# A change to a kernel

A Trainium2 kernel in raw Bass. Each change is traced through the code before it is run; then its result is given, and at the end why.

## The inputs

From the reference program:

~~~python
D_MODEL = 2048
BATCH = 1
SEQ = 256
DEPTH = 1
N_META = 16
BLOCK_Q = 128
D_MIX = D_MODEL
D_ATTN = D_MIX // 2
D_CONV = D_MIX - D_ATTN
ATTN_HEAD_DIM = 128
N_ATTN_HEADS = D_ATTN // ATTN_HEAD_DIM
CONV_GROUP_DIM = 128
N_CONV_GROUPS = D_CONV // CONV_GROUP_DIM
GROUP_DIM = 128
N_GROUPS = D_MIX // GROUP_DIM
CONV_WIDTH = 3
D_FF = -(-8 * D_MODEL // (3 * 256)) * 256
D_IN = 3 * D_ATTN + 3 * D_CONV + N_ATTN_HEADS
EPS = 1e-6
NEG = -1e30
HEAD_DIM = 128
ATTN_WIDTH = D_MODEL // 2
ATTN_HEADS = ATTN_WIDTH // HEAD_DIM
POOL_WIDTH = D_MODEL // 2
POOL_WINDOWS = (2, 4, 8, 16)
POOL_GROUPS = len(POOL_WINDOWS)
POOL_GROUP_WIDTH = POOL_WIDTH // POOL_GROUPS
DILATED_PATTERNS = ((128, 1), (512, 4), (2048, 16))
SUB_BLOCK = 128
D_FF_2 = 4 * D_MODEL
ROPE_THETA = 10000.0
LN_EPS = 1e-5
DEEPNORM_ALPHA = (2.0 * DEPTH) ** 0.25
DEEPNORM_BETA = (8.0 * DEPTH) ** -0.25
IN_WIDTH = 3 * ATTN_WIDTH + POOL_WIDTH + 2 * D_MODEL
_drawn_inputs = setup_inputs
def setup_inputs(seed=0):
    out = dict(first_inputs(seed))
    for name, value in second_inputs(seed + 1).items():
        if name != "x":
            out[name + "_2"] = value
    return out
def setup_inputs(seed=0):
    import zlib
    import numpy as np
    out = dict(_drawn_inputs(seed))
    spreads = {}
    factors = {'out_gain': 3.715,
     'norm_ffn': 5.068,
     'final_norm': 2.877,
     'pool_scale_2': 4.137,
     'ln_mix_b_2': 2.691,
     'ln_ff_b_2': 2.769}
    for name, (base, spread) in spreads.items():
        noise = np.random.default_rng([zlib.crc32(name.encode()), seed]).standard_normal(out[name].shape)
        drawn = base * np.exp(spread * noise) if base else spread * noise
        out[name] = __import__('jax').numpy.asarray(drawn.astype(out[name].dtype))
    for name, factor in factors.items():
        out[name] = (out[name] * factor).astype(out[name].dtype)
    return out
~~~

## The kernel

This version passes the check below. Parts that the changes do not touch are left out, as marked.

~~~python
from contextlib import ExitStack
import numpy as np
import concourse.bass as bass
from concourse import mybir
F32 = mybir.dt.float32
F32R = mybir.dt.float32r
I32 = mybir.dt.int32
ALU = mybir.AluOpType
ACT = mybir.ActivationFunctionType
AX_X = mybir.AxisListType.X
P = 128
D = 2048
KT = D // P
SEQ = 256
META = 16
TOK = META + SEQ
HEADS = 8
# ... lines 18 to 20 left out
RMS_EPS = 1e-6
# ... lines 22 to 30 left out
HEAD_STEPS = 16
# ... lines 32 to 84 left out
        for step in range(len(self.steps)):
            for t in self.finish.get(step, ()):
                t.tau = step
def make_plan():
# ... lines 89 to 134 left out
    for gi, n in enumerate(GROUPS2):
        for b in range(n // BLOCK):
            plan.block("ff1", "w_ff1", base // BLOCK + b, range(4 * b, 4 * b + 4), u16, "b", "pair" if gi else "affine",
                       group=gi)
        for b in range(4):
            last = gi == len(GROUPS2) - 1 and b == 3
            plan.block("ff2", "w_ff2", b, range(4 * b, 4 * b + 4), n // UNIT_K, "a", "pair", tail=3 * last,
# ... lines 142 to 144 left out
class Lane:
    def __init__(self, eng):
        self.e, self.passed = eng, {}
    def wait_ge(self, sem, value):
        if value > self.passed.get(id(sem), 0):
            self.e.wait_ge(sem, value)
            self.passed[id(sem)] = value
def two_blocks(nc, w, tokens, params, consts, mask1, mask2, positions, out):
# ... lines 153 to 156 left out
    with ExitStack() as ctx:
        def sb(name, shape, dt=F32):
            return ctx.enter_context(nc.sbuf_tensor(name, shape, dt))
        def sem(name):
            return ctx.enter_context(nc.semaphore(name))
        ROW, PLACE = SEQ + 2, 48
        TAIL = slice(96, P)
        h = sb("h", [P, KT, TOK])
        a_op = sb("a_op", [P, KT, 2, TOK], F32R)
        a_late = a_op[:, :, :, :].rearrange("p k i t -> p (k i t)").rearrange("p (m c) -> p m c", m=KT // 2)
        b_op = sb("b_op", [P, KT // 2, 4 * TOK], F32R)
        raw = sb("raw", [P, RAW, UNIT])
        w_hi = sb("w_hi", [P, SPLIT, UNIT], F32R)
        w_lo = sb("w_lo", [P, SPLIT, UNIT], F32R)
        q = sb("q", [P, HEADS, SEQ])
        k = sb("k", [P, HEADS, TOK])
        v = sb("v", [P, 3, HEADS * P])
        ytile = sb("ytile", [P, KT, SEQ])
        probs = sb("probs", [P, 2, SEQ + TOK])
        probs_t = sb("probs_t", [P, 2 * SEQ])
        con = sb("con", [P, N_CONST])
        masks = sb("masks", [P, 2 * (P + SEQ)])
        par = sb("par", [P, N_PARAMS])
        ones = sb("ones", [P, P])
        row = sb("row", [P, TOK])
        shift = sb("shift", [P, SEQ])
        turn_tab = sb("turn_tab", [P, 2 * SEQ])
        probs_t2 = turn_tab[:, TOK:TOK + P]
        cosr, sinr = turn_tab[:, 0:SEQ], turn_tab[:, SEQ:2 * SEQ]
        acc = sb("acc", [P, TOK])
        acc2 = sb("acc2", [P, SEQ])
        csum = turn_tab[H8, 0:TOK]
# ... lines 189 to 200 stand in the diff
        side_bank = [ctx.enter_context(nc.psum_tensor(f"side_bank{i}", [P, 512], F32)) for i in range(2)]
        def part(op, kt, i, n=SEQ):
            at = PLACE + ROW * (2 * (kt % 2) + i)
# ... lines 204 to 239 left out
        rms_summed, rms_step, rms_spread, row_ready = (sem("rms_summed"), sem("rms_step"), sem("rms_spread"),
                                                       sem("row_ready"))
        q_scaled, v_turned, v_moved = sem("q_scaled"), sem("v_turned"), sem("v_moved")
        forget_step, c_turned, c_ready = sem("forget_step"), sem("c_turned"), sem("c_ready")
        rows_zeroed, pick_ready, tails_zeroed = sem("rows_zeroed"), sem("pick_ready"), sem("tails_zeroed")
        scored, masked, maxed, exped, normed_p = (sem("scored"), sem("masked"), sem("maxed"), sem("exped"),
                                                  sem("normed_p"))
# ... lines 247 to 254 stand in the diff
        h_normed, v2_scaled, v2_turned, v2_moved = sem("h_normed"), sem("v2_scaled"), sem("v2_turned"), sem("v2_moved")
        scored2, masked2, maxed2, exped2, normed_p2 = (sem("scored2"), sem("masked2"), sem("maxed2"), sem("exped2"),
                                                       sem("normed_p2"))
# ... lines 258 to 312 left out
        CONV0, GU0, V20, U0, BR2, FF0 = (start_of["conv", 0], start_of["gu", 0], start_of["v2", 0], start_of["u", 0],
# ... lines 314 to 317 left out
        def head_at(step, first):
            hd, rest = divmod(step - first, HEAD_STEPS)
            return hd if rest == 0 and 0 <= hd < HEADS else None
        def tiles_at(step, part, *stages):
            for t in finish.get(step - max(0, part - 1), ()):
                if t.stage in stages and t.stage != "pool":
                    yield t
        square_step = {hd: CONV0 + 25 + HEAD_STEPS * hd for hd in range(HEADS)}
        square_step |= {HEADS + j: conv_tile["gate_b", j].tau + (7 if j == 7 else 6) for j in range(8)}
        square_order = sorted(square_step, key=lambda g: (square_step[g], g))
        square_no = {g: i for i, g in enumerate(square_order)}
        square_at = {}
        for g in square_order:
            square_at.setdefault(square_step[g], []).append(g)
        group_calls = [(CONV0 + HEAD_STEPS * 4 + 13, (0, 1, 2, 3)),
                       (conv_tile["gate_b", 3].tau + 13, (8, 9, 10, 11)),
                       (CONV0 + HEAD_STEPS * HEADS + 18, (4, 5, 6, 7)),
                       (conv_tile["gate_b", 7].tau + 13, (12, 13, 14, 15))]
        y1_order = [g for _, groups in group_calls for g in groups]
        y1_no = {g: i for i, g in enumerate(y1_order)}
        pair_at = {}
        pair_base = [0, 2, 4, 6]
        for c, (at, groups) in enumerate(group_calls):
            for x in range(0, len(groups), 2):
                pair_at[at + 4 + x * 2] = (c, pair_base[c] + x // 2, x, groups[x:x + 2])
# ... lines 343 to 369 left out
        side_of, side_release = {}, []
        def sync_program(eng):
# ... lines 372 to 403 left out
            while loaded[0] < len(plan.stream):
                if loaded[0] == gu_units[14]:
                    s.wait_ge(rms_spread, 2)
# ... lines 407 to 418 left out
        def tensor_program(eng):
# ... lines 420 to 427 left out
            def wait_operand(blk, kt):
# ... lines 429 to 431 left out
                elif stage == "out":
                    t_.wait_ge(y1_split, max(y1_no[x] for x in range(kt + 1)) + 1)
# ... lines 434 to 468 left out
            def first_unit(blk):
                for kt in range(UNIT_K):
# ... lines 471 to 476 left out
                    for x, tile in enumerate(blk.tiles):
                        at = kt * BLOCK * P + x * P
                        to = bank_of(tile)[:, 0:TOK]
# ... lines 480 to 484 left out
            def forget_product(blk):
                tile, slot = blk.tiles[0], split_no[blk.units[0]] % SPLIT
                to = bank_of(tile)[0:32 + HEADS, 0:TOK]
# ... lines 488 to 494 left out
            def product_step(blk, units, x):
                tile = blk.tiles[x]
                bank = bank_of(tile)
                cols = "pair" if blk.stage == "conv" and tile.j[0] == "gate_b" else blk.cols
                width = len(blk.tiles) * P
                final = units[-1] == blk.units[-1]
                for u in units:
# ... lines 502 to 504 left out
                    for i, kt in enumerate(ku):
# ... lines 506 to 520 left out
                        else:
                            to = bank[:, 0:n_col]
# ... lines 523 to 543 left out
            def rms(step):
                for r, (at, gap) in enumerate(RMS_AT):
# ... lines 546 to 556 left out
                    if step == at + 4 * gap + (r == 0):
# ... lines 558 to 560 left out
                        for i, s in enumerate(RMS_STARTS[r]):
                            s -= RMS_FROM[r]
                            diag = work[6 + i // 2][:, i % 2 * P:(i % 2 + 1) * P]
                            mm = t_.e.matmul(bank[:, s:s + P], ones[:, :], diag, start=True, stop=True)
                        mm.then_inc(rms_spread)
            def first_mixer(step):
                if step == FORGET + 24:
                    bank = take_side("forget", 0, c_ready, 1)
                    t_.wait_ge(forget_step, 10)
# ... lines 570 to 574 left out
                for tile in tiles_at(step, 3, "v"):
# ... lines 576 to 580 left out
                    for n in range(2):
                        t_.e.transpose(bank[:, n * P:(n + 1) * P], src[:, n * P:(n + 1) * P], ident)
                    t_.e.transpose(bank[:, 2 * P:3 * P], src[:, TOK - P:TOK], ident).then_inc(v_turned)
                if (hd := head_at(step, CONV0)) is not None:
                    bank = take_side("scores", hd, masked, 2 * hd + 2)
                    sel = pick[:, hd:hd + 1].to_broadcast([P, P])
                    t_.wait_ge(q_scaled, hd + 1)
                    t_.wait_ge(k_scaled, hd + 1)
                    t_.wait_ge(forget_step, 11)
# ... lines 590 to 595 left out
                if (hd := head_at(step, CONV0 + 14)) is not None:
                    pr = probs[:, hd % 2, :]
                    for kt in range(2):
                        bank = take_side("probs", (hd, kt), p_moved, 3 * hd + 2 + kt)
                        t_.wait_ge(normed_p, 3 * hd + 3)
                        for i in range(2):
                            mm = t_.e.transpose(bank[:, i * P:(i + 1) * P],
                                                pr[:, i * SEQ + kt * P:i * SEQ + (kt + 1) * P], ident)
                        if kt == 0:
                            mm = t_.e.transpose(bank[:, SEQ:SEQ + P], pr[:, 2 * SEQ + META - P:2 * SEQ + META], ident)
                        mm.then_inc(p_turned)
                if (hd := head_at(step, CONV0 + 23)) is not None:
                    bank = take_side("values", hd, y_attn, hd + 1)
                    hs = slice(hd * P, (hd + 1) * P)
                    t_.wait_ge(p_moved, 3 * hd + 3)
                    t_.wait_ge(v_moved, 2 * hd + 2)
                    t_.e.matmul(bank[:, 0:SEQ], v[:, 0, hs], probs_t[:, 0:SEQ], start=True, stop=False,
                                skip_group_check=True)
                    t_.wait_ge(tails_zeroed, 2)
                    t_.e.matmul(bank[:, P:SEQ], v[:, 2, hs], probs_t2[:, :], start=False, stop=False,
                                skip_group_check=True)
                    t_.e.matmul(bank[:, 0:SEQ], v[:, 1, hs], probs_t[:, SEQ:2 * SEQ], start=False, stop=True,
                                skip_group_check=True).then_inc(attended)
# ... lines 619 to 636 stand in the diff
                    hd = tile.j
                    bank = take_side("v2", hd, v2_moved, hd + 1)
                    t_.wait_ge(v2_scaled, hd + 1)
                    for n in range(2):
                        mm = t_.e.transpose(bank[:, n * P:(n + 1) * P], work[hd % 4][:, n * P:(n + 1) * P], ident)
# ... lines 642 to 649 left out
                if (hd := head_at(step, HEADS2 + 16)) is not None:
                    bank = take_side("probs2", hd, p_moved2, hd + 1)
                    t_.wait_ge(normed_p2, 5 * hd + 5)
                    for a in (0, P, 2 * P):
                        mm = t_.e.transpose(bank[:, a:a + P], probs[:, hd % 2, a:a + P], ident)
                    mm.then_inc(p_turned2)
                if (hd := head_at(step, HEADS2 + 25)) is not None:
                    bank = take_side("values2", hd, attn2_split, hd + 1)
                    hs = slice(hd * P, (hd + 1) * P)
# ... lines 659 to 664 left out
            def layer_norm(step):
                for l in range(2):
                    if step == LN_MEAN_AT[l]:
# ... lines 668 to 670 left out
                        t_.e.matmul(bank[:, 0:SEQ], ones[:, :], acc[:, REAL], start=True, stop=True).then_inc(ln_mean)
# ... lines 672 to 675 left out
                    if step == at:
# ... lines 677 to 680 left out
                        for i in range(2):
                            s = META + i * P
                            t_.e.matmul(bank[:, i:i + 1], acc[:, s:s + P], ones[:, 0:1], start=True, stop=False)
                            t_.e.matmul(bank[:, i:i + 1], h[:, KT - 1, s:s + P], ones[:, 0:1], start=False, stop=True)
                        last = work[(KT - 1) % 3]
                        for i in range(2):
                            t_.e.matmul(bank[:, 2 + i:3 + i], acc2[:, i * P:(i + 1) * P], ones[:, 0:1],
# ... lines 688 to 730 left out
            def end_centring(step):
# ... lines 732 to 742 left out
                if step == LAST + 3:
                    less_mean(0)
                    tiles(1)
                    to = take_side("end_row", 0, row_ready, 5)
# ... lines 747 to 772 left out
        def scalar_program(eng):
            a = Lane(eng)
            def split_hi(m):
# ... lines 776 to 779 left out
                a.e.copy(w_hi[:, m % SPLIT, :], raw[:, u % RAW, :]).then_inc(hi_split)
# ... lines 781 to 792 left out
            def copy_half(tile, y):
                a.wait_ge(tile_done, tile.n + 1)
                a.e.copy(y, bank_of(tile)[:, SEQ:2 * SEQ]).then_inc(half_copied)
            def rms(step):
                for r, (at, gap) in enumerate(RMS_AT):
                    n = len(RMS_STARTS[r])
                    if step == at + gap:
                        a.wait_ge(rms_step, rms_base[r] + 2)
                        a.e.activation(tiny[:, 1, 0:n], tiny[:, 2, 0:n], ACT.Sqrt).then_inc(rms_step)
                    if step == at + 4 * gap + (r == 0):
                        a.wait_ge(rms_spread, r + 1)
# ... lines 804 to 808 left out
                        a.e.copy(row[:, RMS_FROM[r]:TOK],
                                 side_of["rms_spread", r][:, 0:TOK - RMS_FROM[r]]).then_inc(row_ready)
            def first_mixer(step):
                e1 = work[5][H8, :]
                if step == FORGET + 2:
                    a.wait_ge(forget_step, 3)
                    a.e.activation(e1, work[4][H8, :], ACT.Abs).then_inc(forget_step)
                if step == FORGET + 4:
                    a.wait_ge(forget_step, 4)
                    a.e.activation(e1, e1, ACT.Exp, scale=-1.0).then_inc(forget_step)
                if step == FORGET + 8:
                    a.wait_ge(forget_step, 5)
                    a.e.activation(e1, e1, ACT.Ln, bias=1.0).then_inc(forget_step)
                if step == FORGET + 25:
                    a.wait_ge(c_turned, 1)
                    a.e.copy(cq[:, :, :], side_of["forget", 0][:, 0:16].rearrange("p (i h) -> p i h", i=2)).then_inc(c_ready)
                for tile in tiles_at(step, 3, "v"):
                    hd = tile.j
                    bank = side_of["v", hd]
                    a.wait_ge(v_turned, hd + 1)
                    a.e.copy(v[:, 0:2, hd * P:(hd + 1) * P],
                             bank[:, 0:2 * P].rearrange("p (n d) -> p n d", d=P)).then_inc(v_moved)
                    a.wait_ge(tails_zeroed, 2)
                    a.e.copy(v[TAIL, 2, hd * P:(hd + 1) * P], bank[TAIL, 2 * P:3 * P]).then_inc(v_moved)
                if (hd := head_at(step, CONV0 + 3)) is not None:
# ... lines 834 to 838 left out
                if (hd := head_at(step, CONV0 + 15)) is not None:
                    a.wait_ge(attended, hd)
                    for kt in range(2):
                        bank = side_of["probs", (hd, kt)]
# ... lines 843 to 847 left out
                        a.e.copy(probs_t[:, kt * SEQ:(kt + 1) * SEQ], bank[:, 0:SEQ]).then_inc(p_moved)
                if (hd := head_at(step, CONV0 + 24)) is not None:
                    a.wait_ge(attended, hd + 1)
                    a.e.copy(ytile[:, hd, :], side_of["values", hd][:, 0:SEQ]).then_inc(y_attn)
                for g in square_at.get(step, ()):
                    i = square_no[g]
                    if g < HEADS:
                        a.wait_ge(y_attn, g + 1)
                    else:
                        a.wait_ge(y_conv, g - HEADS + 1)
# ... lines 858 to 870 stand in the diff
                                       scale=p_col("out_gain", g)).then_inc(y1_hi)
            def norm_operand(step):
                for r, stage, group, gain in ((1, "out", 0, "norm_ffn"), (2, "down", 3, "final_norm")):
                    for tile in tiles_at(step, 2, stage):
                        if tile.block.group == group:
                            j = tile.j
                            a.wait_ge(bank_free, freed(tile))
                            if j == 0:
                                a.wait_ge(rms_summed, r)
                                if r == 1:
                                    a.wait_ge(y_summed, KT)
                                a.e.activation(acc[:, REAL], h[:, j, REAL], ACT.Square).then_inc(h_squared)
                            else:
# ... lines 884 to 887 left out
                                a.e.activation(square_buf[j % 2][:, :], h[:, j, REAL], ACT.Square).then_inc(h_squared)
# ... lines 889 to 895 left out
            def gated(step):
                for tile in tiles_at(step, 3, "gu"):
                    what, slot = tile.j
                    if what == "up":
# ... lines 900 to 903 left out
                        a.e.copy(part(b_op, slot, 0), work[2 * (slot % 2) + 1][:, 0:SEQ]).then_inc(hidden_hi)
# ... lines 905 to 920 left out
            def second_mixer(step):
# ... lines 922 to 926 left out
                if (hd := head_at(step, HEADS2 + 17)) is not None:
                    a.wait_ge(p_turned2, hd + 1)
                    a.wait_ge(attended2, hd)
                    a.e.copy(probs_t[:, 0:3 * P], side_of["probs2", hd][:, 0:3 * P]).then_inc(p_moved2)
                if (hd := head_at(step, HEADS2 + 26)) is not None:
                    a.wait_ge(attended2, hd + 1)
                    a.wait_ge(tile_done, last_tile["down", 3].n + 1)
                    a.e.copy(part(b_op, hd, 0), side_of["values2", hd][:, 0:SEQ]).then_inc(attn2_hi)
                for tile in tiles_at(step, 8, "v2"):
                    hd = tile.j
                    a.wait_ge(v2_turned, hd + 1)
                    a.e.copy(v[:, 0:2, hd * P:(hd + 1) * P],
                             side_of["v2", hd][:, 0:2 * P].rearrange("p (n d) -> p n d", d=P)).then_inc(v2_moved)
# ... lines 940 to 947 left out
                for tile in tiles_at(step, 1, "k2", "q2"):
# ... lines 949 to 953 left out
                    a.e.copy(o[0:64, 0:SEQ], y[64:128, 0:SEQ]).then_inc(rope_swapped)
                    a.e.copy(o[64:128, 0:SEQ], y[0:64, 0:SEQ]).then_inc(rope_swapped)
                for tile in tiles_at(step, 3, "bp"):
                    if tile.j >= 8:
                        a.wait_ge(merged, tile.j + 1)
                        a.e.copy(part(a_late, tile.j, 0), work[4 + tile.j % 4][:, 0:SEQ]).then_inc(merged_hi)
                if 0 <= step - BR2 < 8:
# ... lines 961 to 963 left out
                    a.e.copy(part(a_late, j, 0), q[:, j, :]).then_inc(merged_hi)
            def layer_norm(step):
                if step == AFFINE:
                    a.wait_ge(params_landed, 16)
                    a.wait_ge(tile_done, last_tile["out", 0].n + 1)
                    for x, name in enumerate(("ln_mix_g", "ln_mix_b")):
                        a.e.copy(affine_column(0, x), par[:, PARAMS[name]:PARAMS[name] + KT].rearrange("p (m o) -> p m o", o=2)).then_inc(affine_hi)
                for l in range(2):
# ... lines 972 to 984 left out
                    if l == 1:
                        if step == LAST + 1:
                            a.e.activation(ln_tiny[:, 4, 0:1], ones[:, 0:1], ACT.Sqrt).then_inc(ln_warm)
# ... lines 988 to 995 left out
                        if step == LAST + 3:
                            a.wait_ge(end_step, 3)
                            a.e.activation(ln_tiny[:, 1, 0:2], ln_tiny[:, 2, 0:2], ACT.Sqrt).then_inc(end_step)
                        if step == LAST + 4:
# ... lines 1000 to 1003 left out
                            a.e.copy(row[:, REAL], side_of["end_row", 0][:, 0:SEQ]).then_inc(row_ready)
# ... lines 1005 to 1137 left out
            a.e.copy(w_hi[:, 0, 0:half], raw[:, 0, 0:half]).then_inc(hi_first)
            first_operand(0)
            a.wait_ge(raw_landed[0], 16)
            a.e.copy(w_hi[:, 0, half:UNIT], raw[:, 0, half:UNIT]).then_inc(hi_split)
# ... lines 1142 to 1163 left out
        def vector_program(eng):
            v_ = Lane(eng)
            def split_lo(m):
                u = split_unit[m]
                v_.wait_ge(hi_split, m + 1)
                if u == f_unit:
                    high = w_hi[:, m % SPLIT, :].rearrange("p (k c) -> p k c", c=64)[:, :, 32:32 + HEADS]
                    whole = raw[:, u % RAW, :].rearrange("p (k c) -> p k c", c=64)[:, :, 32:32 + HEADS]
                    v_.e.tensor_tensor(high, whole, high.bitcast(F32), ALU.subtract).then_inc(lo_split)
                    return
                v_.e.tensor_tensor(w_lo[:, m % SPLIT, :], raw[:, u % RAW, :], w_hi[:, m % SPLIT, :].bitcast(F32),
                                   ALU.subtract).then_inc(lo_split)
            def first_operand(kt):
                v_.wait_ge(in1_hi, kt + 1)
                v_.e.scalar_tensor_tensor(a_op[:, kt, 1, :], h[:, kt, :], p_col("norm_mix", kt),
                                          a_op[:, kt, 0, :].bitcast(F32), ALU.mult, ALU.subtract).then_inc(in1_split)
            def add_square(kt):
# ... lines 1181 to 1183 left out
                v_.e.tensor_tensor(acc[:, :], acc[:, :], work[6 + (kt - 1) % 2][:, :], ALU.add).then_inc(square1_added)
            def join(tile, y):
                v_.wait_ge(half_copied, joined_no[tile.n] + 1)
                v_.e.tensor_tensor(y, y, bank_of(tile)[:, 0:SEQ], ALU.add).then_inc(bank_free)
            def into_h(tile, first_scale=None):
                hr, bank, i = h[:, tile.j, REAL], bank_of(tile), added_no[tile.n]
                v_.wait_ge(tile_done, tile.n + 1)
                if first_scale is None:
                    v_.e.tensor_tensor(hr, hr, bank[:, 0:SEQ], ALU.add).then_inc(half_added)
                else:
                    v_.e.scalar_tensor_tensor(hr, hr, first_scale, bank[:, 0:SEQ], ALU.mult, ALU.add).then_inc(half_added)
                v_.wait_ge(half_added, i + 1)
                v_.e.tensor_tensor(hr, hr, bank[:, SEQ:2 * SEQ], ALU.add).then_inc(bank_free)
            def polish(ms, y, z, sem_, value):
                v_.wait_ge(sem_, value)
                v_.e.tensor_tensor(z, y, y, ALU.mult).then_inc(sem_)
                v_.wait_ge(sem_, value + 1)
                v_.e.tensor_tensor(z, z, ms, ALU.mult).then_inc(sem_)
                v_.wait_ge(sem_, value + 2)
                v_.e.tensor_scalar(z, z, -0.5, 1.5, ALU.mult, ALU.add).then_inc(sem_)
                v_.wait_ge(sem_, value + 3)
                v_.e.tensor_tensor(y, y, z, ALU.mult).then_inc(sem_)
            def rms(step):
                for r, (at, gap) in enumerate(RMS_AT):
                    n = len(RMS_STARTS[r])
                    ms, y, z = tiny[:, 0, 0:n], tiny[:, 1, 0:n], tiny[:, 2, 0:n]
                    if step == at + gap:
                        v_.wait_ge(rms_summed, r + 1)
                        v_.e.tensor_scalar(ms, side_of["rms_sums", r][:, 0:n], 1.0 / D, RMS_EPS, ALU.mult,
                                           ALU.add).then_inc(rms_step)
                        v_.wait_ge(rms_step, rms_base[r] + 1)
                        v_.e.reciprocal(z, ms).then_inc(rms_step)
                    if step == at + 3 * gap:
                        polish(ms, y, z, rms_step, rms_base[r] + 3)
                        v_.wait_ge(rms_step, rms_base[r] + 7)
                        if r == 0:
# ... lines 1220 to 1226 stand in the diff
                            diag = work[6 + i // 2][:, i % 2 * P:(i % 2 + 1) * P]
                            v_.e.tensor_scalar(diag, ident, tiny[:, 1, i:i + 1], None, ALU.mult).then_inc(rms_step)
            def first_mixer(step):
                j, rest = divmod(step - (Q0 + 14), 2)
# ... lines 1231 to 1235 left out
                if step == FORGET:
                    v_.wait_ge(rms_spread, 1)
# ... lines 1238 to 1240 left out
                    v_.e.tensor_tensor(z, z, e1, ALU.add).then_inc(forget_step)
                    v_.wait_ge(row_ready, 1)
                    v_.wait_ge(forget_step, 1)
                    v_.e.tensor_tensor(z, z, row[H8, :], ALU.mult).then_inc(forget_step)
                    v_.wait_ge(forget_step, 2)
                    v_.wait_ge(params_landed, 16)
                    bf = par[H8, PARAMS["b_f"]:PARAMS["b_f"] + 1]
                    v_.e.tensor_scalar(z, z, bf, None, ALU.add).then_inc(forget_step)
                    v_.e.tensor_scalar(cneg, row[:, :], 0.0, None, ALU.mult).then_inc(rows_zeroed)
                if step == FORGET + 15:
                    v_.wait_ge(forget_step, 6)
                    v_.e.tensor_scalar(z, z, 0.0, None, ALU.min).then_inc(forget_step)
                    v_.wait_ge(forget_step, 7)
                    v_.e.tensor_tensor(z, z, e1, ALU.subtract).then_inc(forget_step)
                    v_.wait_ge(forget_step, 8)
                    v_.wait_ge(set_up, 3)
                    v_.e.tensor_tensor_scan(csum, m, z, 0.0, ALU.mult, ALU.add).then_inc(forget_step)
                    v_.wait_ge(forget_step, 9)
                    v_.wait_ge(rows_zeroed, 1)
                    v_.e.tensor_scalar(cneg[H8, :], csum, -1.0, None, ALU.mult).then_inc(forget_step)
                    v_.wait_ge(forget_step, 10)
                    v_.e.scalar_tensor_tensor(cneg[32:32 + HEADS, :], csum, -1.0, cneg[H8, :].bitcast(F32), ALU.mult,
# ... lines 1263 to 1268 stand in the diff
                    v_.wait_ge(bank_free, freed(tile))
                    v_.e.scalar_tensor_tensor(q[:, tile.j, :], y, SCALE, row[:, REAL], ALU.mult,
                                              ALU.mult).then_inc(q_scaled)
# ... lines 1272 to 1279 left out
                groups(step)
                convolution(step)
            def attention(step):
                if (hd := head_at(step, CONV0 + 1)) is not None:
                    bank = side_of["scores", hd]
# ... lines 1285 to 1290 left out
                    for i, (s, n, o) in enumerate(((0, KEYS1[0], 0), (SEQ, KEYS1[1], KEYS1[0]))):
                        v_.e.scalar_tensor_tensor(probs[:, hd % 2, s:s + n], bank[:, o:o + n], cq[:, i, hd:hd + 1],
                                                  masks[:, o:o + n], ALU.add, ALU.add).then_inc(masked)
# ... lines 1294 to 1299 left out
                if (hd := head_at(step, CONV0 + 5)) is not None:
                    l, r = soft[:, hd % 2, 1, :], soft[:, hd % 2, 2, :]
                    v_.wait_ge(exped, 2 * hd + 2)
                    v_.e.reciprocal(r, l).then_inc(normed_p)
                    v_.wait_ge(normed_p, 3 * hd + 1)
# ... lines 1305 to 1351 stand in the diff
                    if what == "h":
                        y, u = work[2 + j % 2], work[j % 2][:, 0:SEQ]
                        v_.wait_ge(gated_c, j + 1)
                        v_.e.tensor_scalar(u, y[:, 0:SEQ], p_col("conv_w", j), None, ALU.mult).then_inc(conv_done)
                        for tap in (1, 2):
                            v_.wait_ge(conv_done, 3 * j + tap)
                            v_.e.scalar_tensor_tensor(u, y[:, tap:tap + SEQ], p_col("conv_w", 8 * tap + j), u,
                                                      ALU.mult, ALU.add).then_inc(conv_done)
# ... lines 1360 to 1374 left out
            def norm_operand(step):
                for r, stage, group, gain in ((1, "out", 0, "norm_ffn"), (2, "down", 3, "final_norm")):
                    for tile in tiles_at(step, 2, stage):
                        if tile.block.group == group:
                            j = tile.j
                            v_.wait_ge(norm_hi, KT * (r - 1) + j + 1)
                            v_.e.scalar_tensor_tensor(part(a_late, j, 1), h[:, j, REAL], p_col(gain, j),
                                                      part(a_late, j, 0).bitcast(F32), ALU.mult,
                                                      ALU.subtract).then_inc(norm_split)
            def gated(step):
                for tile in tiles_at(step, 4, "gu"):
                    what, slot = tile.j
                    if what == "up":
                        n = hidden_base[tile.block.group] + slot
                        v_.wait_ge(hidden_hi, n + 1)
                        v_.e.tensor_tensor(part(b_op, slot, 1), work[2 * (slot % 2) + 1][:, 0:SEQ],
                                           part(b_op, slot, 0).bitcast(F32), ALU.subtract).then_inc(hidden_split)
# ... lines 1392 to 1405 left out
                if step == GU0 + 51:
                    v_.wait_ge(positions_landed, 16)
                    v_.wait_ge(rms_spread, 2)
# ... lines 1409 to 1417 left out
                if step == GU0 + 52:
# ... lines 1419 to 1421 left out
                    for i, c in enumerate((part1, part2, part3)):
                        v_.wait_ge(angle_step, 4 + i)
                        v_.e.scalar_tensor_tensor(ang, n, -c, ang, ALU.mult, ALU.add).then_inc(angle_step)
# ... lines 1425 to 1427 left out
                if step == GU0 + 54:
                    v_.wait_ge(angles_turned, 2)
                    v_.e.tensor_scalar(sinr, sinr, con[:, C_SIGN:C_SIGN + 1], None, ALU.mult).then_inc(angle_step)
                    v_.e.tensor_scalar(ang, ang, -1.0, float(np.pi / 2), ALU.mult, ALU.add).then_inc(angle_step)
# ... lines 1432 to 1455 left out
            def attention2(step):
                spans = ((0, P), (P, SEQ))
                if (hd := head_at(step, HEADS2 + 1)) is not None:
# ... lines 1459 to 1462 left out
                    v_.e.scalar_tensor_tensor(probs[:, hd % 2, 0:P + SEQ], side_of["scores2", hd][:, 0:P + SEQ], SCALE,
                                              masks[:, 0:P + SEQ], ALU.mult, ALU.add).then_inc(masked2)
# ... lines 1465 to 1470 left out
                if (hd := head_at(step, HEADS2 + 5)) is not None:
# ... lines 1472 to 1478 left out
                    v_.e.reciprocal(r, l).then_inc(normed_p2)
# ... lines 1480 to 1774 left out
        def pool_program(eng):
# ... lines 1776 to 1804 left out
            def second_mixer(step):
# ... lines 1806 to 1848 left out
                for tile in tiles_at(step, 2, "bp"):
# ... lines 1850 to 1856 left out
                    g.e.tensor_tensor(q[:, j, :] if j < 8 else y, y, ytile[:, sig, :], ALU.add).then_inc(merged)
            def layer_norm(step):
                for l in range(2):
                    for tile in tiles_at(step, 1, "out2" if l == 0 else "ff2"):
                        j = tile.j
                        if (l == 0 or tile.block.group == 3) and 1 <= j < 4:
# ... lines 1863 to 1866 left out
                            g.e.tensor_tensor(acc[:, REAL], acc[:, REAL], h[:, j, REAL], ALU.add).then_inc(ln_summed)
                    for j in centre_at[l].get(step - 1, ()):
                        if 1 <= j < 4 or l == 1 and 12 <= j < KT - 1:
# ... lines 1870 to 1873 left out
                            g.e.tensor_tensor(acc[:, REAL], acc[:, REAL], h[:, j, REAL], ALU.add).then_inc(ln_summed)
                            g.wait_ge(ln_squared, KT * l + j + 1)
                            g.e.tensor_tensor(acc2[:, :], acc2[:, :], work[j % 3][:, 0:SEQ], ALU.add).then_inc(ln_summed)
# ... lines 1877 to 1882 left out
            g.e.memset(ones[:, :], 1.0).then_inc(set_up)
# ... lines 1884 to 1930 left out
def kernel(**inputs):
    import concourse.bacc as bacc
# ... lines 1933 to 1940 left out
    for at in (0, 32):
# ... lines 1942 to 1979 left out
    con, mask1, mask2 = shape_constants()
    positions = np.broadcast_to(a["positions_2"][0][None, :], (P, SEQ))
    arrays = {f"in_{n}": x for n, x in weights.items()}
# ... lines 1983 to 1989 stand in the diff
    two_blocks(nc, {n: aps[f"in_{n}"] for n in weights}, aps["in_tokens"], aps["in_params"], aps["in_consts"],
               aps["in_mask1"], aps["in_mask2"], aps["in_positions"], out)
    r = run_bass_kernel_spmd(nc, [arrays], core_ids=[0])
    got = r.results[0]["out"]
    return np.ascontiguousarray(got.transpose(2, 1, 0)).reshape(1, SEQ, D)
~~~

## The check

Each version is built for the chip and then run in the instruction-level simulator with its race detector on. The run must end, and the outputs must be finite and agree with the reference within bounds. A version can fail by a data race, a semaphore race, a deadlock, NaN or inf, wrong values, a read of memory that it has not written, or a refusal by the build. The simulator fills memory that was never written with NaN and refuses most reads of bytes that still belong to an earlier tile.

## Change 1, to the kernel above

~~~diff
--- before.py
+++ after.py
@@ -189,12 +189,17 @@
         last_slot = b_op[:, KT // 2 - 1, PLACE + 2 * ROW:PLACE + 4 * ROW]
         cneg, pick = last_slot[:, 0:TOK], last_slot[:, TOK:TOK + HEADS]
         cq = sb("cq", [P, 2, HEADS])
-        gms = sb("gms", [P, KT, 2])
         work = [sb(f"work{i}", [P, TOK]) for i in range(8)]
         tiny = sb("tiny", [P, 3, 16])
         soft = sb("soft", [P, 2, 3, 2])
         ln_tiny = sb("ln_tiny", [P, 6, 4])
         minus = sb("minus", [P, 1])
+        square_hi = [sb(f"square_hi{i}", [P, SEQ], F32R) for i in range(2)]
+        square_lo = [sb(f"square_lo{i}", [P, SEQ], F32R) for i in range(2)]
+        group_ms = sb("group_ms", [P, 2, SEQ])
+        scale_hi, scale_lo = sb("scale_hi", [P, SEQ], F32R), sb("scale_lo", [P, SEQ], F32R)
+        group_pick = sb("group_pick", [P, 5], F32R)
+        group_y, group_z = work[6][:, 0:SEQ], work[7][:, 0:SEQ]
         ident = con[:, C_IDENT:C_IDENT + P]
         square_buf = (acc2, shift)
         out_bank = [ctx.enter_context(nc.psum_tensor(f"out_bank{i}", [P, 512], F32)) for i in range(OUT_BANKS)]
@@ -247,8 +252,8 @@
         p_turned, p_moved, attended, y_attn = sem("p_turned"), sem("p_moved"), sem("attended"), sem("y_attn")
         gated_c, conv_done, gated_b, y_conv = sem("gated_c"), sem("conv_done"), sem("gated_b"), sem("y_conv")
         y_squared, y_summed, y_mean = sem("y_squared"), sem("y_summed"), sem("y_mean")
-        group_step, group_diag, group_spread, group_normed = (sem("group_step"), sem("group_diag"),
-                                                              sem("group_spread"), sem("group_normed"))
+        group_step, group_spread, group_normed = sem("group_step"), sem("group_spread"), sem("group_normed")
+        square_cast, square_split, group_pick_ready = sem("square_cast"), sem("square_split"), sem("group_pick_ready")
         gu_scaled, gate_silu, up_gated = sem("gu_scaled"), sem("gate_silu"), sem("up_gated")
         angle_step, angles_turned, angles_ready = sem("angle_step"), sem("angles_turned"), sem("angles_ready")
         rope_swapped, rope_cos, rope_sin, roped = sem("rope_swapped"), sem("rope_cos"), sem("rope_sin"), sem("roped")
@@ -619,18 +624,21 @@
                 for g in square_at.get(step - 3, ()):
                     i = square_no[g]
                     bank = take_side("square", g, y_mean, i + 1)
-                    t_.wait_ge(y_squared, i + 1)
-                    for n in range(2):
-                        mm = t_.e.matmul(bank[:, n:n + 1], square_buf[i % 2][:, n * P:(n + 1) * P], ones[:, 0:1],
-                                         start=True, stop=True)
-                    mm.then_inc(y_summed)
-                if step - 3 in pair_at:
-                    c, pair, x, groups = pair_at[step - 3]
+                    t_.wait_ge(group_pick_ready, 2)
+                    t_.wait_ge(square_split, i + 1)
+                    all_rows = group_pick[:, 4:5].to_broadcast([P, P])
+                    t_.e.matmul(bank[:, 0:SEQ], all_rows, square_hi[i % 2][:, :], start=True, stop=False)
+                    t_.e.matmul(bank[:, 0:SEQ], all_rows, square_lo[i % 2][:, :], start=False,
+                                stop=True).then_inc(y_summed)
+                if step - 2 in pair_at:
+                    c, pair, x, groups = pair_at[step - 2]
                     bank = take_side("groups", pair, group_normed, 2 * pair + 2)
-                    t_.wait_ge(group_diag, 4 * pair + 4)
-                    for i in range(4):
-                        diag = work[6 + i // 2][:, i % 2 * P:(i % 2 + 1) * P]
-                        mm = t_.e.matmul(bank[:, i * P:(i + 1) * P], ones[:, :], diag, start=True, stop=True)
+                    t_.wait_ge(group_step, 8 * c + 8)
+                    for i in range(2):
+                        one_row = group_pick[:, x + i:x + i + 1].to_broadcast([P, P])
+                        to = bank[:, i * SEQ:(i + 1) * SEQ]
+                        t_.e.matmul(to, one_row, scale_hi[:, :], start=True, stop=False)
+                        mm = t_.e.matmul(to, one_row, scale_lo[:, :], start=False, stop=True)
                     mm.then_inc(group_spread)
             def second_mixer(step):
                 for tile in tiles_at(step, 7, "v2"):
@@ -858,13 +866,14 @@
                     if i >= 2:
                         a.wait_ge(y_summed, i - 1)
                     a.e.activation(square_buf[i % 2][:, :], ytile[:, g, :], ACT.Square).then_inc(y_squared)
+                    a.wait_ge(y_squared, i + 1)
+                    a.e.copy(square_hi[i % 2][:, :], square_buf[i % 2][:, :]).then_inc(square_cast)
                 for c, (at, groups) in enumerate(group_calls):
                     if step == at:
-                        n = 2 * len(groups)
-                        a.wait_ge(group_step, 6 * c + 1)
-                        a.e.activation(tiny[:, 1, 0:n], tiny[:, 2, 0:n], ACT.Sqrt).then_inc(group_step)
-                if step - 5 in pair_at:
-                    c, pair, x, groups = pair_at[step - 5]
+                        a.wait_ge(group_step, 8 * c + 1)
+                        a.e.activation(group_y, group_z, ACT.Sqrt).then_inc(group_step)
+                if step - 4 in pair_at:
+                    c, pair, x, groups = pair_at[step - 4]
                     for i, g in enumerate(groups):
                         a.wait_ge(group_normed, 2 * pair + 1 + i)
                         a.e.activation(part(b_op, g, 0), ytile[:, g, :], ACT.Copy,
@@ -1220,7 +1229,7 @@
                             v_.wait_ge(square1_added, KT - 1)
                             v_.wait_ge(consts_landed, 16)
                         if r == 1:
-                            v_.wait_ge(group_spread, 8)
+                            v_.wait_ge(group_step, 32)
                         if r == 2:
                             v_.wait_ge(angles_turned, 3)
                         for i in range(n):
@@ -1263,6 +1272,8 @@
                                               ALU.subtract).then_inc(forget_step)
                     v_.wait_ge(consts_landed, 16)
                     v_.e.tensor_tensor(pick, ident[:, H8], ident[:, 32:32 + HEADS], ALU.add).then_inc(pick_ready)
+                    v_.e.tensor_scalar(group_pick[:, 0:4], ident[:, 0:P:32], 1.0, None, ALU.mult).then_inc(group_pick_ready)
+                    v_.e.tensor_scalar(group_pick[:, 4:5], ones[:, 0:1], 1.0, None, ALU.mult).then_inc(group_pick_ready)
                 for tile in tiles_at(step, 1, "q"):
                     y = work[tile.j % 4][:, 0:SEQ]
                     v_.wait_ge(row_ready, 1)
@@ -1305,47 +1316,52 @@
                     for i, (s, n) in enumerate(((0, KEYS1[0]), (SEQ, KEYS1[1]))):
                         pr = probs[:, hd % 2, s:s + n]
                         v_.e.tensor_scalar(pr, pr, r[:, i:i + 1], None, ALU.mult).then_inc(normed_p)
+                for g in square_at.get(step - 1, ()):
+                    i = square_no[g]
+                    v_.wait_ge(square_cast, i + 1)
+                    v_.e.tensor_tensor(square_lo[i % 2][:, :], square_buf[i % 2][:, :],
+                                       square_hi[i % 2][:, :].bitcast(F32), ALU.subtract).then_inc(square_split)
                 for g in square_at.get(step - 4, ()):
                     i = square_no[g]
+                    c, x = divmod(y1_no[g], 4)
+                    at = slice(32 * x, 32 * x + 32)
                     v_.wait_ge(y_summed, i + 1)
-                    v_.e.tensor_scalar(gms[:, g, :], side_of["square", g][:, 0:2], 1.0 / P, RMS_EPS, ALU.mult,
-                                       ALU.add).then_inc(y_mean)
+                    if c >= 2:
+                        v_.wait_ge(group_step, 8 * (c - 2) + 8)
+                    v_.e.tensor_scalar(group_ms[at, c % 2, :], side_of["square", g][at, 0:SEQ], 1.0 / P, RMS_EPS,
+                                       ALU.mult, ALU.add).then_inc(y_mean)
             def groups(step):
                 for c, (at, gs) in enumerate(group_calls):
-                    n = 2 * len(gs)
-                    ms = gms[:, gs[0]:gs[-1] + 1, :].rearrange("p g i -> p (g i)")
-                    y, z = tiny[:, 1, 0:n], tiny[:, 2, 0:n]
+                    ms = group_ms[:, c % 2, :]
                     if step == at:
+                        if c == 0:
+                            v_.wait_ge(rms_spread, 1)
+                            v_.wait_ge(forget_step, 9)
                         v_.wait_ge(y_mean, max(square_no[g] for g in gs) + 1)
-                        v_.e.reciprocal(z, ms).then_inc(group_step)
+                        v_.e.reciprocal(group_z, ms).then_inc(group_step)
                     if step == at + 2:
-                        polish(ms, y, z, group_step, 6 * c + 2)
-                if step - 4 in pair_at:
-                    c, pair, x, gs = pair_at[step - 4]
+                        polish(ms, group_y, group_z, group_step, 8 * c + 2)
+                        v_.wait_ge(group_step, 8 * c + 6)
+                        v_.wait_ge(group_spread, 2 * c)
+                        v_.e.tensor_scalar(scale_hi[:, :], group_y, 1.0, None, ALU.mult).then_inc(group_step)
+                        v_.wait_ge(group_step, 8 * c + 7)
+                        v_.e.tensor_tensor(scale_lo[:, :], group_y, scale_hi[:, :].bitcast(F32),
+                                           ALU.subtract).then_inc(group_step)
+                if step - 3 in pair_at:
+                    c, pair, x, gs = pair_at[step - 3]
                     bank = side_of["groups", pair]
                     for i, g in enumerate(gs):
                         v_.wait_ge(group_spread, pair + 1)
                         v_.wait_ge(y_squared, square_no[g] + 1)
                         v_.e.tensor_tensor(ytile[:, g, :], ytile[:, g, :], bank[:, i * SEQ:(i + 1) * SEQ],
                                            ALU.mult).then_inc(group_normed)
-                if step - 6 in pair_at:
-                    c, pair, x, gs = pair_at[step - 6]
+                if step - 5 in pair_at:
+                    c, pair, x, gs = pair_at[step - 5]
                     for i, g in enumerate(gs):
                         v_.wait_ge(y1_hi, 2 * pair + 1 + i)
                         v_.e.scalar_tensor_tensor(part(b_op, g, 1), ytile[:, g, :], p_col("out_gain", g),
                                                   part(b_op, g, 0).bitcast(F32), ALU.mult,
                                                   ALU.subtract).then_inc(y1_split)
-                if step in pair_at:
-                    c, pair, x, gs = pair_at[step]
-                    v_.wait_ge(group_step, 6 * c + 6)
-                    if pair == 0:
-                        v_.wait_ge(rms_spread, 1)
-                    else:
-                        v_.wait_ge(group_spread, pair)
-                    for i in range(4):
-                        diag = work[6 + i // 2][:, i % 2 * P:(i % 2 + 1) * P]
-                        col = 2 * x + i
-                        v_.e.tensor_scalar(diag, ident, tiny[:, 1, col:col + 1], None, ALU.mult).then_inc(group_diag)
             def convolution(step):
                 for tile in tiles_at(step, 3, "conv"):
                     what, j = tile.j
@@ -1983,7 +1999,7 @@
     arrays |= {"in_tokens": tokens, "in_params": params, "in_consts": con, "in_mask1": mask1,
                "in_mask2": mask2, "in_positions": positions}
     arrays = {n: np.ascontiguousarray(x) for n, x in arrays.items()}
-    nc = bacc.Bacc("TRN2", target_bir_lowering=False, num_devices=1)
+    nc = bacc.Bacc("TRN2", target_bir_lowering=False, num_devices=1, dynamic_dma_scratch_size=8192)
     aps = {n: nc.dram_tensor(n, x.shape, mybir.dt.from_np(x.dtype), kind="ExternalInput").ap()
            for n, x in arrays.items()}
     out = nc.dram_tensor("out", (P, KT, SEQ), F32, kind="ExternalOutput").ap()
~~~

### Trace

1. The hunks in diff order.
   - Buffers: `gms` goes. `square_hi`, `square_lo`, `group_ms`, `scale_hi`/`scale_lo` and `group_pick` arrive; `group_y`, `group_z` name `work[6]`, `work[7]`.
   - Semaphores: `group_diag` goes; `square_cast`, `square_split`, `group_pick_ready` arrive.
   - Tensor: the square sum becomes two F32R matmuls of 256 columns into a side bank. The group spread becomes two matmuls per group, at offset 2 instead of 3.
   - Scalar: a `square_hi` copy per square; the root runs on `work[6..7]`; the out-gain step moves to offset 4.
   - Vector: `rms` 1 waits `group_step` 32; `group_pick` is built; `square_lo`, `group_ms`, `scale_hi`/`scale_lo` are written; the diagonal block goes.
   - Build: `dynamic_dma_scratch_size=8192`.

2. Does it fit SBUF? Per partition, the four square buffers take 4096 bytes, `group_ms` 2048, the scale pair 2048, `group_pick` 20 (32 if padded). Sum 8224. `gms` gave back 16*2*4 = 128, so growth is 8096. The Trainium skill gives the descriptor scratch as 16 KiB; cut to 8192 it returns 8192. The net is 96 bytes less than before. The scratch serves SWDGE only; whether the pool program issues a DMA stands in left-out lines. Two more semaphores is small.

3. `group_pick`: columns 0 to 3 read `ident[:, 0:P:32]`, that is columns 0, 32, 64, 96; column 4 reads `ones[:, 0:1]`. Two lines above stands `v_.wait_ge(consts_landed, 16)`, which covers `ident`. Is `ones` written by then? Pool's memset does it. Vector passed `v_.wait_ge(rms_spread, 1)` at FORGET, and that count comes from matmuls with `ones[:, :]` as operand, so the memset is done. Tensor waits `group_pick_ready` 2. Column 4 broadcast to [P, P] is an all-ones stationary; column x+i picks partition 32*(x+i). The broadcast form already stands for `pick`, a view of F32R `b_op`, and both operands here are F32R written as F32R.

4. Square chain, i = 0: ACT squares into `acc2`, waits `y_squared` 1, copies to `square_hi[0]`, `square_cast` 1. Vector one step later waits 1, writes `square_lo[0]`, `square_split` 1. Tensor at +3 waits 1, accumulates hi then lo, `y_summed` 1. Vector at +4 writes rows and increments `y_mean`.
   At i = 2 the buffers recur. ACT waits `y_summed` 1, meaning both matmuls of square 0 are complete. Those waited `square_split` 1, so vector's reads of `square_buf[0]` and `square_hi[0]` are over. Vector's write of `square_lo[0]` waits `square_cast` 3, behind that same ACT wait. At i = 15 ACT waits `y_summed` 14, the same shape. Afterwards `norm_operand` reuses `acc2` and `shift` behind `y_summed` KT = 16, which implies all sixteen splits. The slots are safe.

5. `group_ms`: `y1_no` gives groups 0..3 c=0, 8..11 c=1, 4..7 c=2, 12..15 c=3, x from 0 to 3. Rows `32*x` to `32*x+32` over four squares cover all 128 partitions, and the reciprocal waits `y_mean` up to the largest of the four, so no unwritten row is read. PSUM input and SBUF output share a start partition of 0, 32, 64 or 96.
   Slot c % 2 is reused at c=2 behind `group_step` 8. Is that a wait of vector upon its own later code? Square 4 is at CONV0+89, so this write is at CONV0+93; call 0's `at` is CONV0+77, its finish CONV0+79. It lies earlier. For c=3 the write is at tau(gate_b 4)+10, against call 1's finish at tau(gate_b 3)+15. It needs those tiles more than about five steps apart; the plan's lines are left out. With sixteen steps per head this spacing is likely, but the printed lines do not settle it.

6. `group_step` for c=0: reciprocal 1; ACT waits 1, root gives 2; `polish` from 2 adds four, giving 6; `scale_hi` waits 6, gives 7; `scale_lo` waits 7, gives 8. For c=3 the run is 25 to 32. Tensor waits 8c+8, `rms` 1 waits 32. The root of c=1 waits 9, which cannot come before `scale_lo` of c=0 has finished with `group_y`. Counts agree.

7. Overwriting `scale_hi` waits `group_spread` 2c. Pairs 2(c-1) and 2(c-1)+1 give exactly 2c, so earlier reads are complete. Could it lock? Tensor spreads pair 1 of c=0 at at+10 = CONV0+87. That needs `group_step` 8 from at+2 and a side bank. Vector's wait for 2 is at call 1's at+2, whose step depends on the left-out plan. Vector multiplies pair 0 at at+7. With call 1 well after call 0, nothing circles.

8. `work[6]`, `work[7]` are now written at `at`, four steps sooner than the diagonals were. Who read them before? The first `rms` diagonals, closed by `rms_spread` 1. The scan's `m` may live there in left-out lines; `forget_step` 9 follows the scan. Printed convolution uses `work[0..3]`. Later, `rms` 1 rewrites `work[6]` after `group_step` 32, and no tensor read of either remains, so dropping `group_spread` 8 loses nothing.

9. Side banks. At CONV0+87 tensor takes one for `values` of head 4 (23+64), then one for pair 1. Pair 0 took its bank at CONV0+83, released by vector at CONV0+84; `scores` of head 5 at CONV0+80 is released at CONV0+81. Both are free in program order. The Trainium skill says `first_mm` clears the whole bank's bits; here group i=0 has both its matmuls issued before i=1 starts, so nothing still accumulating is cleared. Each output is at most 512 columns in one bank.

10. Pair offsets: tensor 2, vector 3, ACT 4, vector 5. `group_normed` 2*pair+1+i and `y1_hi` keep their counts. The multiply by the bank still waits `y_squared`, so ACT's read of `ytile` is over. No printed line still names `gms` or `group_diag`.

11. Values: hi plus lo keeps nearly full fp32 squares; the sum is scaled by 1/P with epsilon; root and polish run on rows equal within each 32-block, and the picked row is 32*(x+i), matching `at`. In-place polish operands overlap exactly, element for element.

12. Weighing: no fault is established. The riskiest new access is the reuse of `work[6..7]` as group scratch, closed by `v_.wait_ge(rms_spread, 1)` and `v_.wait_ge(forget_step, 9)` before, and `v_.wait_ge(group_step, 32)` after. Remaining doubt is the unseen tile spacing for c=3 and the smaller DMA scratch. The forecast is a pass.

Verdict before the run: it passes the check (chance of passing: 83 in 100).

### Result

The version passed the check. It also gave the right result on a Trainium2 chip.

## Why change 1 passed

A near version deadlocked:

~~~text
DeadlockException: Deadlock detected!
simulate(): machine quiescent with 12 timeline(s) still parked — deadlock:
  Core 0: ACT waits for PE, PE waits for ACT.
  Core 0: ACT is stuck at I-18526 (TensorCopy, kernel.py:803): tile_done (Sem127) is 36 and must be >= 37. PE I-1937 (Matmult, kernel.py:525) would add 1, but comes 6 instructions after I-1931, where PE is stuck; 428 more instructions would add to it.
  Core 0: PE is stuck at I-1931 (EventSemaphore, just before kernel.py:630): p_moved (Sem174) is 15 and must be >= 17. ACT I-18528 (Activation, kernel.py:854) would add 1, but comes 1 instruction after I-18526, where ACT is stuck; 8 more instructions would add to it.
[cut]
~~~

From that version to this one:

~~~diff
--- before.py
+++ after.py
@@ -335,5 +335,5 @@
         for g in square_order:
             square_at.setdefault(square_step[g], []).append(g)
-        group_calls = [(CONV0 + HEAD_STEPS * 4 + 15, (0, 1, 2, 3)),
+        group_calls = [(CONV0 + HEAD_STEPS * 4 + 13, (0, 1, 2, 3)),
                        (conv_tile["gate_b", 3].tau + 13, (8, 9, 10, 11)),
                        (CONV0 + HEAD_STEPS * HEADS + 18, (4, 5, 6, 7)),
@@ -622,5 +622,5 @@
                     t_.e.matmul(bank[:, 0:SEQ], v[:, 1, hs], probs_t[:, SEQ:2 * SEQ], start=False, stop=True,
                                 skip_group_check=True).then_inc(attended)
-                for g in square_at.get(step - 5, ()):
+                for g in square_at.get(step - 3, ()):
                     i = square_no[g]
                     bank = take_side("square", g, y_mean, i + 1)
@@ -1317,10 +1317,10 @@
                         pr = probs[:, hd % 2, s:s + n]
                         v_.e.tensor_scalar(pr, pr, r[:, i:i + 1], None, ALU.mult).then_inc(normed_p)
-                for g in square_at.get(step - 2, ()):
+                for g in square_at.get(step - 1, ()):
                     i = square_no[g]
                     v_.wait_ge(square_cast, i + 1)
                     v_.e.tensor_tensor(square_lo[i % 2][:, :], square_buf[i % 2][:, :],
                                        square_hi[i % 2][:, :].bitcast(F32), ALU.subtract).then_inc(square_split)
-                for g in square_at.get(step - 6, ()):
+                for g in square_at.get(step - 4, ()):
                     i = square_no[g]
                     c, x = divmod(y1_no[g], 4)
~~~

The easiest place to break was the turn of the two side banks. For group 4, `square_step` is CONV0+25+64 = CONV0+89. `square_at.get(step - 3, ())` puts its sum at CONV0+92, and vector releases the bank through `y_mean` at CONV0+93. Head 5's probability transposes take both banks at CONV0+94, so the square does not queue behind them.

The near version used `step - 5`: CONV0+94, in the same step and, by code order, after those transposes. The message fits: PE is parked on `p_moved` 17 = 3*5+2+0, the release of `("probs", (5, 0))`; 15 means that heads 0 to 4 were moved. ACT makes that copy from CONV0+95 on, but I-18526, waiting for `tile_done` 37, stands ahead of it. PE I-1937, which gives 37, comes 6 instructions after stuck I-1931. Each in-order queue holds the other's signal behind its own wait. The rule comes from the code and the message: a bank must not be taken behind a release that the other engine issues only after waiting for later work of the taker.

The sum therefore goes before the transposes, and vector's split and mean move to +1 and +4 with it.

The trace in hindsight. The trace foresaw the pass but did not check the deciding place: step 9 traced the side banks at CONV0+80 to CONV0+87 for `values` of head 4 and pair 1 only, never the square's own turn at CONV0+92 against the transposes at CONV0+94. Step 7's lock search covered `group_spread`, and step 12 named `work[6..7]` as the riskiest access. The recounts of steps 2, 5, 6 and 7 stand (8096 bytes of growth, CONV0+93, 25 to 32, CONV0+87). Steps 2, 5, 7 and 8 leaned on left-out lines, and the gate_b spacing in step 5 was a guess. The run settles that spacing and the reduced DMA scratch for this kernel and its inputs.

To carry over. When a step offset moves a user of a rotating PSUM bank, work out who took that bank last and which engine releases it. Then check that the releasing engine has no earlier wait for work that the taker issues later.
